# A change to a kernel

A Trainium2 kernel in raw Bass. Each change is traced through the code before it is run; then its result is given, and at the end why.

## The inputs

From the reference program:

~~~python
D_MODEL = 1024
BATCH = 1
SEQ = 256
DEPTH = 1
GRID_W = 64
CTX_LEN = 256
N_FOURIER_GROUPS = 4
FOURIER_GROUP_DIM = 128
FOURIER_WIDTH = N_FOURIER_GROUPS * FOURIER_GROUP_DIM
NA_HEADS = 8
HEAD_DIM = 64
NA_WIDTH = NA_HEADS * HEAD_DIM
IN_WIDTH = FOURIER_WIDTH + 3 * NA_WIDTH
WIN_ROWS = 8
WIN_COLS = 16
N_BRANCHES = 2
D_FF = 4 * D_MODEL
ROPE_THETA = 10000.0
NORM_EPS = 1e-6
N_MOD = 6
N_MEM = 256
ATT_HEADS = 4
ATT_WIDTH = ATT_HEADS * HEAD_DIM
CONV_WIDTH = 384
CONV_KERNEL = 31
CONV_PAD = CONV_KERNEL // 2
RWKV_HEADS = 6
RWKV_WIDTH = RWKV_HEADS * HEAD_DIM
MIX_WIDTH = ATT_WIDTH + CONV_WIDTH + RWKV_WIDTH
DECAY_RANK = 64
ICLR_RANK = 64
GATE_RANK = 128
RWKV_PROJ = 3 * RWKV_WIDTH + 2 * DECAY_RANK + 2 * ICLR_RANK + GATE_RANK
IN_PROJ = ATT_WIDTH + 2 * CONV_WIDTH + RWKV_PROJ
N_EXPERTS = 16
EXPERT_FF = 1024
CAPACITY_FACTOR = 2
LN_EPS = 1e-5
GN_EPS = 64e-5
L2_EPS = 1e-12
DECAY_SCALE = 0.606531
_drawn_inputs = setup_inputs
def setup_inputs(seed=0):
    out = dict(first_inputs(seed))
    for name, value in second_inputs(seed + 1).items():
        if name != "x":
            out[name + "_2"] = value
    return out
def setup_inputs(seed=0):
    import zlib
    import numpy as np
    out = dict(_drawn_inputs(seed))
    spreads = {}
    factors = {'norm1_g': 6.484,
     'norm2_g': 3.012,
     'q_norm_g': 8.0,
     'k_norm_g': 8.0,
     'rpb': 8.0,
     'norm_mem_g_2': 8.0,
     'conv_b_2': 8.0,
     'conv_ln_g_2': 15.42,
     'conv_ln_b_2': 64.0,
     'k_k_2': 26.538,
     'k_a_2': 2.788,
     'lnx_g_2': 19.476,
     'lnx_b_2': 64.0,
     'norm_ffn_g_2': 3.643,
     'r_k_2': 4.62}
    for name, (base, spread) in spreads.items():
        noise = np.random.default_rng([zlib.crc32(name.encode()), seed]).standard_normal(out[name].shape)
        drawn = base * np.exp(spread * noise) if base else spread * noise
        out[name] = __import__('jax').numpy.asarray(drawn.astype(out[name].dtype))
    for name, factor in factors.items():
        out[name] = (out[name] * factor).astype(out[name].dtype)
    return out
~~~

## The kernel

This version passes the check below. Parts that the changes do not touch are left out, as marked.

~~~python
from collections import deque
from contextlib import ExitStack
import numpy as np
import concourse.bass as bass
from concourse import mybir
F32 = mybir.dt.float32
F32R = mybir.dt.float32r
U8 = mybir.dt.uint8
ALU = mybir.AluOpType
ACT = mybir.ActivationFunctionType
AX = mybir.AxisListType
MUL, ADD, SUB = ALU.mult, ALU.add, ALU.subtract
DECAY = 0.606531
SLAB = 2048
NRING = 5
AR = 144 * 256
# ... lines 17 to 30 left out
    at, out = 0, {}
# ... lines 32 to 38 left out
def dense_order():
# ... lines 40 to 44 left out
    o += [("m1", s) for s in range(16)] + [("m2", s) for s in range(16)]
# ... lines 46 to 56 left out
HALVED = ("win", "gate", "fo", "ao", "wo", "m1", "m2", "win2")
# ... lines 58 to 69 left out
    def wait_ge(self, sem, value):
        if value > self.past.get(sem, 0):
            self.past[sem] = value
            self.e.wait_ge(sem, value)
# ... lines 74 to 82 left out
    def mark(self, what, key=None, n=1):
        v = self.count[what] = self.count.get(what, 0) + n
        assert not self.final or key is None or v <= self.known[what, key], (what, key)
        if not self.final:
            self.known[what, key] = v
        return self.sem(what), n
    def at(self, what, key):
        assert not self.final or (what, key) in self.known, (what, key)
        return self.sem(what), self.known.get((what, key), 0)
    def now(self, what):
        return self.sem(what), self.count[what]
# ... lines 94 to 98 left out
        self.of, self.before, self.outs, self.fulls = {}, {}, {}, {}
# ... lines 100 to 102 left out
    def take(self, key):
        assert key not in self.seen, key
        self.seen[key] = 0
        i = self.of[key] = self.turn.popleft()
        self.before[key] = self.due[i]
        return self.t[i]
    def free_at(self, key):
        return self.s_empty[self.of[key]], self.before[key]
    def fin(self, key, give=True):
        i = self.of[key]
        self.fills[i] += 1
        self.fulls[key] = self.fills[i]
        if give:
            self.give(key)
        return self.s_full[i], 1
# ... lines 118 to 121 left out
    def full(self, key):
        return self.s_full[self.of[key]], self.fulls[key]
# ... lines 124 to 128 left out
    def emptied(self, key, n=None):
        i = self.of[key] if key in self.of else 0
        if not self.final:
            return self.s_empty[i], 0
        return self.s_empty[i], self.before[key] + (n or self.outs[key])
def build(nc, xT, cT, memT, pack, bias, const, masks, w, out):
    ctx = ExitStack()
    with ctx:
        def sb(name, shape, dt=F32):
            return ctx.enter_context(nc.sbuf_tensor(name, shape, dt))
        def sem(name):
            return ctx.enter_context(nc.semaphore(name))
        packt = sb("packt", [128, PN])
        constt = sb("constt", [128, CN + NM // 4])
        maskt = constt[:, CN:CN + NM // 4].bitcast(U8)
        small = sb("small", [128, 820])
# ... lines 145 to 150 stand in the diff
        mark, at, now = tally.mark, tally.at, tally.now
        psum = Banks([ctx.enter_context(nc.psum_tensor(f"bank{i}", [128, 512], F32)) for i in range(8)], sem)
        full, emptied, out_of, fin = psum.full, psum.emptied, psum.out, psum.fin
        def pk(name):
            a, n = PO[name]
            return packt[:, a:a + n]
# ... lines 157 to 165 left out
        def region(kb, *dims):
            n = int(np.prod(dims))
            a = int(kb * 256)
            assert a + n <= AR, (kb, dims)
            v = arena[:, a:a + n]
            names = "abcd"[:len(dims)]
            if len(dims) > 1:
                v = v.rearrange(f"p ({' '.join(names)}) -> p {' '.join(names)}",
                                **{names[i]: dims[i] for i in range(len(dims))})
            return v
        def half(v):
            width = NRING * SLAB if v.name == "ring" else AR
            row, a = divmod(v.offset, width)
# ... lines 179 to 184 stand in the diff
            return v.rearrange("p a t -> p (a t)")
        def tiles(v):
            return v.rearrange("p c (i t) -> p (c i) t", i=2)
        ident, ones = cn("ident"), cn("ones")
        X = region(0, 8, 256)
        C = region(8, 8, 256)
# ... lines 191 to 215 left out
        CQ, SQ = region(116, 2, 64), region(116.5, 2, 64)
        CK, SK = region(117, 2, 64), region(117.5, 2, 64)
        RS = region(118, 512)
        RS2 = region(118, 256)
        KH = packt[:, N0:N0 + 512].rearrange("p (j t) -> p j t", j=2)
        VH = packt[:, N0 + 512:N0 + 1024].rearrange("p (j t) -> p j t", j=2)
        MG = C
        M2 = region(48, 4, 512)
        MGH = region(104, 8, 256)
        H = region(16, 8, 256)
        HH = region(8, 8, 256)
        SQ1 = region(32, 8, 256)
        MF = region(104, NM)
        A = region(32, 32, 256)
        AH = region(68, 32, 256)
        SQ3 = region(104, 8, 256)
        KH2, VH2 = region(64, 2, 256), region(66, 2, 256)
        MIX = region(8, 8, 256)
        PF = region(24, 12, 256)
        VAL = region(68, 3, 256)
        GA = region(80, 3, 256)
        RAW = region(83.5, 4, 258)
        P2 = region(96, 2, 512)
        PT2 = region(100, 2, 512)
# ... lines 240 to 283 left out
        mod = tiny(96).rearrange("p (m b) -> p m b", m=48)
# ... lines 285 to 288 left out
        gs2 = tiny(8)
# ... lines 290 to 301 left out
        bada = pk("bada")
        smu = pk("smu").rearrange("p (a c) -> p a c", a=2)
        wr = pk("wr").rearrange("p (k e) -> p k e", k=8)
        dn = cn("dftn").rearrange("p (s m t) -> p s m t", s=2, m=2)
        cw = pk("convw").rearrange("p (c k) -> p c k", c=3)
        lm = maskt[:, 0:LEVELS * 384].rearrange("p (l m) -> p l m", l=LEVELS)
        si = maskt[:, LEVELS * 384:LEVELS * 384 + 512].rearrange("p (d m) -> p d m", d=2)
        loaded = {n: (sem(f"s_{n}"), 16) for n in
                  ("pack", "id", "mem", "x", "c", "const", "pack2", "bias", "mask")}
        ring_at = [ring[:, i * SLAB:(i + 1) * SLAB] for i in range(NRING)]
# ... lines 312 to 315 left out
        slots += [(region(kb, SLAB), sem(f"s_r{kb}")) for kb in free_kb]
# ... lines 317 to 319 left out
        home = [0, 1] + [2 + g % NRING for g in range(ND - 2)]
        used = [2 + (ND - 2 + i) % NRING for i in range(NRING)]
        first = [used[0]] + list(range(7, 18)) + used[1:] + [18, 19]
        for j in range(len(EXPERT)):
            home.append(first[j] if j < len(first) else home[ND + j - len(first)])
# ... lines 325 to 338 left out
        def eat(x, key=None):
            if key is not None:
                ended[x] = ("full", key)
                return fin(key)
            ended[x] = ("own", x)
            return mark("eaten", x)
        LATE = STEP["win2", WIN2[1]]
        def hi_at(c):
            kb = (136, 120, 128)[c % 3] if c < LATE else (136, 72, 88)[(c - LATE) % 3]
# ... lines 348 to 359 left out
        def three(pairs):
            return [x for (ah, al), (bh, bl) in pairs for x in ((ah, bh), (ah, bl), (al, bh))]
        def both(v, *where):
            return [x[where] for x in v]
        ALL = slice(None)
# ... lines 365 to 381 left out
        def bank(key):
            return psum.t[psum.of[key]] if key in psum.of else psum.t[0]
# ... lines 384 to 387 left out
        def tensor(pe):
            e = pe.e
            def take(key):
                b = psum.take(key)
                pe.wait_ge(*psum.free_at(key))
                return b
            def dot(dst, pairs, start=True, stop=True):
                last = len(pairs) - 1
                for j, (l, r) in enumerate(pairs):
                    x = e.matmul(dst, l, r, start=start and j == 0, stop=stop and j == last)
                return x
# ... lines 399 to 403 left out
            def weight2(x, k):
                pe.wait_ge(*cut_done(STEP[x]))
                return hi_lo(x, k)
# ... lines 407 to 411 left out
            def warm(key, n):
                b = take(key)
                dot(b[:, 0:256], [(ident, constt[:, 0:256])] * n).then_inc(*out_of(key))
                psum.give(key)
            def ada(part, k0, n, b):
                for k in range(k0, k0 + n):
                    x = ("ada", 8 * part + k)
                    wv = weight(x, 4)
                    quarters(b, [c2v[:, k, :]] * 4, wv, k).then_inc(*eat(x, ("ada", part) if k == 7 else None))
# ... lines 421 to 438 left out
            dot(b[:, 0:256], [(ones, SQR[:, k, 0:256]) for k in range(8)]).then_inc(*fin(("xsq", 0)))
            wv = weight(("mk", 0), 8)
# ... lines 441 to 446 left out
            x.then_inc(*eat(("mk", 0), "kh"))
# ... lines 448 to 451 left out
            dot(b[:, 0:256], [(ones, SQR[:, k, 256:512]) for k in range(8)]).then_inc(*fin(("xsq", 1)))
            ada(0, 2, 2, ab)
            wv = weight(("mv", 0), 8)
# ... lines 455 to 458 left out
            x.then_inc(*eat(("mv", 0), "vh"))
            ada(0, 4, 4, ab)
            ada_turn(0, MR0)
            def first_slab(got):
                x = ("win", 4)
                wv = hi_lo(x, 8)
# ... lines 465 to 478 left out
                z.then_inc(*eat(x))
            def rows(what, names, n_tiles):
                keys = [(what, tl) for tl in range(n_tiles)]
                got = [take(key) for key in keys]
                for h, n in enumerate(names):
# ... lines 484 to 487 left out
                    wv = weight2(x, 8)
                    for tl in range(n_tiles):
                        z = dot(got[tl][:, h * 256:(h + 1) * 256],
                                three((hx(k, tl * 128, (tl + 1) * 128), both(wv, ALL, k)) for k in range(8)))
                        last = tl == n_tiles - 1
                        if h and last:
                            z.then_inc(*eat(x, keys[tl]))
                        elif h:
                            z.then_inc(*fin(keys[tl]))
                        elif last:
                            z.then_inc(*eat(x))
            def columns(x, key, y):
                wv = weight2(x, 8)
# ... lines 501 to 504 left out
                z.then_inc(*eat(x, key))
# ... lines 506 to 517 left out
            for m in range(2):
                for g2 in range(2):
                    pe.wait_ge(*emptied(("f", g2)))
                    b = take(("u", m, g2))
                    for j in range(2):
                        x = dot(b[:, j * 256:(j + 1) * 256],
                                [(FT[:, 2 * g2 + j, m * 128:(m + 1) * 128], cn("dftc"))])
                    x.then_inc(*fin(("u", m, g2)))
            for g2 in range(2):
# ... lines 527 to 530 left out
                for j in range(2):
                    x = dot(b[:, j * 256:(j + 1) * 256],
# ... lines 533 to 549 left out
            def weigh(u):
# ... lines 551 to 555 left out
                dot(b[:, 0:64], [(PT[:, u % 3, j * 128:(j + 1) * 128], V[:, j, h * 64:(h + 1) * 64])
# ... lines 557 to 581 left out
            for name, yv in (("fo", (YFH, YF)), ("ao", (YAH, YA))):
                for s in range(2):
                    x = (name, s)
                    wv = weight2(x, 4)
                    for i in range(2):
# ... lines 587 to 590 left out
                        for j in range(2):
                            col = (2 * i + j) * 128
                            z = dot(b[:, j * 256:(j + 1) * 256],
                                    three((both(wv, ALL, k, slice(col, col + 128)), [half(v[:, k, :]) for v in yv])
                                          for k in range(4)))
                        z.then_inc(*(eat(x, key) if i else fin(key)))
            nb = take("x1_sq")
            for s in range(4):
                x = ("wo", s)
                wv = weight2(x, 8)
                b = take(x)
                for j in range(2):
                    for k in range(8):
                        if k % 2 == 0:
                            pe.wait_ge(*at("mg_dve" if k > 3 else "mg_pool", ("lo", k // 2)))
                        z = dot(b[:, j * 256:(j + 1) * 256],
                                three([(both(wv, ALL, k, slice(j * 128, (j + 1) * 128)),
                                        (half(MGH[:, k, :]), half(MG[:, k, :])))]), k == 0, k == 7)
                z.then_inc(*eat(x, x))
# ... lines 610 to 615 left out
                norm_add("x1_sq", nb, SQ1, c)
            warm("warm1", 7)
            def by_h(x, lo):
                wv = weight2(x, 8)
                b = take(x)
                for j in range(2):
                    for k in range(8):
                        pe.wait_ge(*at(lo, k))
                        z = dot(b[:, j * 256:(j + 1) * 256],
# ... lines 625 to 632 stand in the diff
                wv = weight2(x, 16)
                if s % 2 == 0:
# ... lines 635 to 642 stand in the diff
                    norm_add("x2_sq", nb, SQ3, c - 1)
            pe.wait_ge(*at("sq3", 7))
            norm_add("x2_sq", nb, SQ3, 7)
            warm("warm2", 7)
            def in_step(s):
                by_h(("win2", s), "h2_lo")
            def key_norm():
                for n in range(2):
                    b = take(("kk", n))
                    for c in range((2, 1)[n]):
                        pe.wait_ge(*at("kk_sq", 2 * n + c))
                        x = dot(b[:, c * 256:(c + 1) * 256], [(cn("blk"), LW[:, 2 * n + c, :])])
                    x.then_inc(*fin(("kk", n)))
            def up(d):
                pe.wait_ge(*loaded["pack2"])
                for name, row in (("dup", 9), ("iup", 10)):
                    pe.wait_ge(*(at("wd", 0) if row == 9 else at("pf", 10)))
                    for c in range(3):
                        key = (name, d, c)
                        b = take(key)
                        dot(b[:, 0:256], [(pk(name)[64 * d:64 * d + 64, c * 128:(c + 1) * 128],
                                           PF[64 * d:64 * d + 64, row, :])]).then_inc(*fin(key))
            def mem_scores(h):
# ... lines 666 to 669 left out
                for q in range(2):
                    x = dot(b[:, q * 256:(q + 1) * 256],
# ... lines 672 to 679 left out
            def mem_weigh(h):
                pe.wait_ge(*emptied(("mp", h)))
                b = take(("mo", h))
                for q in range(2):
                    x = dot(b[:, q * 64:(q + 1) * 64],
# ... lines 685 to 732 left out
            def heads(key, pairs, apart):
                b = [take((*key, n)) for n in range(2)]
                for h in (0, 2, 4, 1, 3, 5):
                    if apart and h % 2:
                        pe.wait_ge(*at("even", (key, 2 if h < 4 else 4)))
                    x = dot(b[h // 4][:, (h % 4) * 128:(h % 4 + 1) * 128], pairs(h))
# ... lines 739 to 742 left out
            def batch(d, m, piece):
# ... lines 744 to 755 left out
                if piece == 0:
                    pe.wait_ge(*at("kr_pool", d))
                    pe.wait_ge(*at("bg", (d, 1)))
                    for p in range(3):
# ... lines 760 to 764 left out
                        for n in range(2):
                            kr, be, ga = operands(2 * p + n)
                            dot(bx[n][:, 128:384], [(be, flat(kr))]).then_inc(*fin(("bx", d, q, p, n)))
# ... lines 768 to 828 left out
            def out_first(c):
# ... lines 830 to 832 left out
                dot(b[:, 0:256], [(wo2(k, c), MIX[:, k, :]) for k in range(5)]).then_inc(
                    *(eat(("wo2", 0), ("xa", c)) if c == 7 else fin(("xa", c))))
            def out_rest(m, s):
# ... lines 836 to 841 left out
                x.then_inc(*(eat(("wo2", 3), ("x3", m, s)) if m == 0 and s == 3 else fin(("x3", m, s))))
            def route(m, piece):
# ... lines 844 to 854 left out
                dot(b[:, 0:16], [(X[:, k, where], wr[:, k, :]) for k in range(8)]).then_inc(*fin(("logit", m)))
# ... lines 856 to 887 left out
            def chain_d(i):
                if i in (9, 10):
# ... lines 890 to 892 left out
                    dot(b[:, 0:384], [(PF[:, 11, m * 128:(m + 1) * 128], pk("gup"))]).then_inc(*fin(("gup", m)))
# ... lines 894 to 928 left out
            def gate_up(ex):
                b = take(("gu", ex))
                for k in range(8):
                    x = ("gu", 8 * ex + k)
                    wv = weight(x, 4)
                    pe.wait_ge(*emptied(("xe", ex // 8, k // 2)))
                    quarters(b, [XE[:, k, ex * 32:(ex + 1) * 32]] * 4, wv, k).then_inc(
# ... lines 936 to 942 left out
            def down(g, fh):
                es_ = range(4 * g, 4 * g + 4)
                b = take(("ye", g, fh))
                for k in range(8):
# ... lines 947 to 951 left out
                    wv = weight(x, 4)
                    for ex in es_:
                        pe.wait_ge(*emptied(("hid", ex)))
                    quarters(b, [HID[:, ex % 8, k % 4, 32 * (k // 4):32 * (k // 4) + 32] for ex in es_], wv, k).then_inc(
# ... lines 956 to 993 left out
        def scalar(ac):
            e = ac.e
            def act(dst, src, func, bias=0.0, scale=1.0, accum=None):
                if accum is None:
                    return e.activation(dst, src, func, bias=bias, scale=scale)
                return e.activation(dst, src, func, bias=bias, scale=scale, accum_out=accum)
            def copy_out(key, dst, src, func=ACT.Copy, scale=1.0):
                ac.wait_ge(*full(key))
                act(dst, src, func, scale=scale).then_inc(*out_of(key))
            def two_blocks(key):
                return bank(key)[:, :].rearrange("p (j t) -> p j t", j=2)
            def cut(c):
# ... lines 1006 to 1009 left out
                act(half(hi_at(c)), slots[home[PLACE[x]]][0], ACT.Copy).then_inc(*mark("hi_act", c))
# ... lines 1011 to 1014 left out
            act(c2, pk("c2"), ACT.Tanh, scale=0.5).then_inc(*mark("c2_act", 0))
            ac.wait_ge(*loaded["mem"])
            for k in range(8):
                act(SQM[:, k, :], MEM[:, k, :], ACT.Square).then_inc(*mark("sqm", k))
            root("mem_sq", RS3, None)
            ac.wait_ge(*loaded["x"])
            act(SQR[:, :, 0:256], X, ACT.Square).then_inc(*mark("sqr", 0))
            root(("xsq", 0), RS[:, 0:256], None)
            copy_out("kh", KH, two_blocks("kh"))
            ac.wait_ge(*loaded["c"])
            act(SQR[:, :, 256:512], C, ACT.Square).then_inc(*mark("sqr", 1))
            root(("xsq", 1), RS[:, 256:512], None)
            copy_out("vh", VH, two_blocks("vh"))
# ... lines 1028 to 1031 left out
            for k in range(8):
                act(half(HXH[0][:, k, :]), HX[:, k, 0:256], ACT.Identity, scale=gs1[:, k, 0:1],
                    bias=mod[:, k, 0:1]).then_inc(*mark("hx_act", (0, k)))
            cut(1)
            cut(2)
            for k in range(8):
                act(half(HXH[1][:, k, :]), HX[:, k, 256:512], ACT.Identity, scale=gs1[:, k, 1:2],
                    bias=mod[:, k, 1:2]).then_inc(*mark("hx_act", (1, k)))
            def square_row(z):
                key = (("k", 0), ("k", 1), ("k", 2), ("k", 3), ("q", 0), ("q", 1))[z]
                ac.wait_ge(*full(key))
                act(QNR[:, z, :], bank(key)[:, :], ACT.Square).then_inc(*mark("nr_act", z))
# ... lines 1044 to 1055 left out
            for n in range(2):
                cut(8 + n)
                copy_out(("f", n), FT[:, 2 * n:2 * n + 2, :], two_blocks(("f", n)))
# ... lines 1059 to 1064 left out
            for g2 in range(2):
                ac.wait_ge(*full(("yf", g2)))
                act(half(YFH[:, 2 * g2:2 * g2 + 2, :]), two_blocks(("yf", g2)), ACT.Copy).then_inc(*mark("yf_act", g2))
            for u in range(18):
                if u < 16:
                    ac.wait_ge(*at("sc_dve", ("max", u)))
                    ac.wait_ge(*full(("yf", 1) if u < 3 else ("pt", u - 3)))
                    act(P[:, u % 3, :], bank(("s", u))[:, :], ACT.Exp, bias=stat[:, 0, u:u + 1],
                        accum=stat[:, 1, u:u + 1]).then_inc(*out_of(("s", u)))
                    s = u // 2
                    if u % 2 == 0:
                        copy_out(("g", s), TH[:, 2 * s:2 * s + 2, :], two_blocks(("g", s)), ACT.Tanh, 0.5)
# ... lines 1077 to 1093 left out
            for qt in range(2):
                ac.wait_ge(*full(("ya", qt)))
                act(half(YAH[:, :, qt * 128:(qt + 1) * 128]),
                    bank(("ya", qt))[:, :].rearrange("p (c t) -> p c t", c=4), ACT.Copy).then_inc(*mark("ya_act", qt))
            for c in (19, 20, 21):
                cut(c)
            for s in range(4):
                cut(22 + s)
                for c in (2 * s, 2 * s + 1):
                    ac.wait_ge(*emptied(("wo", s), 1 + c % 2))
                    if s == 0:
                        for g in range(8):
                            ac.wait_ge(*at("th", g))
                        ac.wait_ge(*at("gs", 2))
                        for n in range(4):
                            ac.wait_ge(*at("mg_dve" if n > 1 else "mg_pool", ("lo", n)))
                    act(SQ1[:, c, :], X[:, c, :], ACT.Square).then_inc(*mark("sq1", c))
                    act(H[:, c, :], X[:, c, :], ACT.Copy, scale=gs2[:, c:c + 1]).then_inc(*mark("xg", c))
            def high(k, bias, lo):
                ac.wait_ge(*at("h_dve", (lo, k)))
                act(half(HH[:, k, :]), H[:, k, :], ACT.Identity, bias=bias).then_inc(*mark("h_act", (lo, k)))
            root("x1_sq", RS2, None)
            ac.wait_ge(*full(("wo", 3)))
            for k in range(8):
# ... lines 1118 to 1127 stand in the diff
                if s % 2:
                    c = s // 2
                    ac.wait_ge(*emptied(("m2", 2, c)))
                    act(SQ3[:, c, :], X[:, c, :], ACT.Square).then_inc(*mark("sq3", c))
                    act(H[:, c, :], X[:, c, :], ACT.Copy, scale=pk("nmix")[:, c:c + 1]).then_inc(*mark("xg2", c))
            root("x2_sq", RS2, None)
            ac.wait_ge(*eaten(("m2", 15)))
            for k in range(8):
                high(k, 0.0, "h2_lo")
            ac.wait_ge(*eaten(("m2", 15)))
            def in_step(s):
                n = WIN2.index(s)
                if n == 0:
                    cut(58)
                    cut(59)
# ... lines 1143 to 1146 left out
                for j in range(2):
                    c = 2 * s + j
                    bv = bank(key)[:, j * 256:(j + 1) * 256]
                    if c < 2:
                        act(QH[:, c, :], bv, ACT.Copy).then_inc(*out_of(key))
                    elif c < 5:
                        act(VAL[:, c - 2, :], bv, ACT.Copy).then_inc(*out_of(key))
                    elif c < 8:
                        act(GA[:, c - 5, :], bv, ACT.Tanh, scale=0.5).then_inc(*out_of(key))
                    else:
# ... lines 1157 to 1159 left out
                        act(RAW[:, c % 4, 1:257], bv, ACT.Copy).then_inc(*out_of(key))
                        ac.wait_ge(*at("small_pool", "c0"))
                        act(PF[:, c, :], bv, ACT.Copy, scale=c0[:, c:c + 1]).then_inc(*out_of(key))
            def key_squares():
                for c in range(3):
                    ac.wait_ge(*at("key_dve", ("k", c)))
                    act(LW[:, c, :], KK[:, c, :], ACT.Square).then_inc(*mark("kk_sq", c))
            def key_root():
                ac.wait_ge(*emptied(("kk", 0)))
                ac.wait_ge(*emptied(("kk", 1)))
                act(flat(X1), flat(X1), ACT.Sqrt).then_inc(*mark("kk_root", 0))
            def key_rest():
# ... lines 1172 to 1174 left out
                act(PF[:, 11, :], PF[:, 11, :], ACT.Tanh, scale=0.5).then_inc(*mark("sg_act", 0))
            def up(d):
                for name, dst, b0 in (("dup", LW, 0), ("iup", AA, 6)):
# ... lines 1178 to 1182 left out
                    for c in range(3):
                        key = (name, d, c)
                        ac.wait_ge(*full(key))
                        act(dst[:, c, :], bank(key)[:, 0:256], ACT.Tanh, scale=0.5,
                            bias=hw[:, b0 + 3 * d + c:b0 + 3 * d + c + 1]).then_inc(*out_of(key))
            def exps(d):
                x1v, x2v = tiles(X1), tiles(LW)
                ac.wait_ge(*at("dec_dve", (d, "x1")))
                if d == 0:
                    act(BG[d][:, :, 1, :], x1v, ACT.Exp, scale=-1.0).then_inc(*mark("exps", (d, 2)))
# ... lines 1193 to 1195 left out
                else:
                    act(KR[d][:, :, 0, :], x1v, ACT.Exp, scale=-1.0).then_inc(*mark("exps", (d, 0)))
                    ac.wait_ge(*at("dec_dve", (d, "x2")))
                    act(KR[d][:, :, 1, :], x2v, ACT.Exp, scale=-1.0).then_inc(*mark("exps", (d, 1)))
# ... lines 1200 to 1202 left out
            def mem_exp(h):
# ... lines 1204 to 1206 left out
                for q in range(2):
                    act(P2[:, h % 2, q * 256:(q + 1) * 256], bank(("ms", h))[:, q * 256:(q + 1) * 256], ACT.Exp,
                        scale=0.125, bias=s2[:, 1, h, q:q + 1], accum=s2[:, 2, h, q:q + 1]).then_inc(*out_of(("ms", h)))
# ... lines 1210 to 1263 left out
            def group_norm(m, piece):
                if piece == 0:
                    ac.wait_ge(*at("gn_dve", (m, "centred")))
                    ac.wait_ge(*at("bonus", "p"))
                    act(GN[m], Y[:, m, :], ACT.Square).then_inc(*mark("gn_sq", m))
# ... lines 1269 to 1273 left out
            def route(m, piece):
                v = lambda n: rst[:, n, m:m + 1]
                if piece == 0:
                    for n in range(2):
# ... lines 1278 to 1281 left out
                        act(SCR, bank(("rx", m, n))[:, :], ACT.Square, accum=v(n)).then_inc(*mark("scr", (m, n)))
# ... lines 1283 to 1287 left out
                else:
                    for n in range(2):
                        ac.wait_ge(*at("rt_dve", (m, "rsq")))
                        ac.wait_ge(*y_full(0, 1))
                        act(half(XNH[:, m, n * 512:(n + 1) * 512]), bank(("rx", m, n))[:, :], ACT.Copy,
                            scale=v(0)).then_inc(*mark("xn_act", (m, n)))
# ... lines 1294 to 1311 left out
            def chain_c(i):
                if i == 35:
                    ac.wait_ge(*at("cv_dve", "centred"))
                    act(CSQ, CA, ACT.Square).then_inc(*mark("cv_sq", 0))
                elif i == 36:
                    root("cv_var", CR, None)
                elif i == 37:
                    ac.wait_ge(*at("cv_dve", ("ln", 2)))
                    act(CSQ, CA, ACT.Tanh, scale=0.5).then_inc(*mark("cv_sq", 1))
# ... lines 1321 to 1326 left out
            def gate_up_out(ex):
# ... lines 1328 to 1333 left out
                act(TMP[:, ex % 2, :, :], bank(("hid", ex))[:, :].rearrange("p (c n) -> p c n", c=4)[:, :, 0:64],
                    ACT.Tanh, scale=0.5).then_inc(*mark("gate_act", ex))
            for ex in range(17):
# ... lines 1337 to 1341 left out
                if ex and ex % 4 == 0:
                    g = ex // 4 - 1
                    for fh in range(2):
# ... lines 1345 to 1347 left out
                        if g == 3:
                            for c in range(4 * fh, 4 * fh + 4):
                                ac.wait_ge(*emptied(("cb", 3, c // 2)))
                                act(SQ4[:, c, :], X[:, c, :], ACT.Square).then_inc(*mark("sq4", c))
# ... lines 1352 to 1356 left out
        def vector(dv):
            e = dv.e
            def tt(dst, a, b, op):
                return e.tensor_tensor(dst, a, b, op)
# ... lines 1361 to 1364 left out
            def stt(dst, a, s, b, op0, op1):
                return e.scalar_tensor_tensor(dst, a, s, b, op0, op1)
            def two_blocks(key):
                return bank(key)[:, :].rearrange("p (j t) -> p j t", j=2)
            def cut(c):
# ... lines 1370 to 1373 left out
                tt(half(v), v, hi32(hi_at(c)), SUB).then_inc(*mark("lo_dve", c))
            def mean_eps(key, dst, scale, eps):
                dv.wait_ge(*full(key))
                ts(dst, bank(key)[:, 0:256], scale, eps, MUL, ADD).then_inc(*out_of(key))
# ... lines 1378 to 1382 left out
            ts(c2, c2, 0.5, 0.5, MUL, ADD).then_inc(*mark("c2_dve", "half"))
# ... lines 1384 to 1389 left out
            for k in range(8):
                stt(MEM[:, k, :], MEM[:, k, :], pk("nmem")[:, k:k + 1], RS3, MUL, MUL).then_inc(*mark("mem_n", k))
# ... lines 1392 to 1407 left out
            stt(gs1, mod[:, 8:16, :], 1.0, pk("n1").unsqueeze(2).to_broadcast([128, 8, 2]), ADD, MUL).then_inc(*mark("gs", 1))
            dv.wait_ge(*now("gs"))
            for k in range(8):
                x = HX[:, k, 0:256]
                dv.wait_ge(*at("hx_act", (0, k)))
                ts(x, x, gs1[:, k, 0:1], mod[:, k, 0:1], MUL, ADD).then_inc(*mark("hx_dve", k))
                dv.wait_ge(*now("hx_dve"))
                tt(half(x), x, hi32(HXH[0][:, k, :]), SUB).then_inc(*mark("hx_lo", (0, k)))
            cut(1)
            cut(2)
            for k in range(8):
                x = HX[:, k, 256:512]
                dv.wait_ge(*at("hc_pool", k))
                tt(half(x), x, hi32(HXH[1][:, k, :]), SUB).then_inc(*mark("hx_lo", (1, k)))
            def norm_rope(z):
# ... lines 1423 to 1428 left out
                e.tensor_reduce(r, nv, AX.X, ADD).then_inc(*mark("nr_dve", (z, "sum")))
# ... lines 1430 to 1457 left out
            for m in range(2):
                for g2 in range(2):
                    key = ("u", m, g2)
                    dv.wait_ge(*full(key))
                    e.tensor_copy(UC[:, m, 2 * g2:2 * g2 + 2, :], two_blocks(key)).then_inc(*out_of(key))
            for g2 in range(2):
                g = slice(2 * g2, 2 * g2 + 2)
                dv.wait_ge(*at("yf_act", g2))
                tt(half(YF[:, g, :]), two_blocks(("yf", g2)), hi32(YFH[:, g, :]), SUB).then_inc(*out_of(("yf", g2)))
            def scores(u):
# ... lines 1468 to 1471 left out
                tt(b[:, 0:256], b[:, 0:256], BIv[:, 2 * h + qt, :], ADD).then_inc(*mark("sc_dve", ("bias", u)))
                dv.wait_ge(*now("sc_dve"))
                e.tensor_reduce(stat[:, 0, u:u + 1], b[:, :], AX.X, ALU.max, negate=True).then_inc(*mark("sc_dve", ("max", u)))
# ... lines 1475 to 1498 left out
            stt(gs2, mod[:, 32:40, 0], 1.0, pk("n2"), ADD, MUL).then_inc(*mark("gs", 2))
            for qt in range(2):
                where = slice(qt * 128, (qt + 1) * 128)
                dv.wait_ge(*at("ya_act", qt))
                tt(half(YA[:, :, where]), bank(("ya", qt))[:, :].rearrange("p (c t) -> p c t", c=4), hi32(YAH[:, :, where]),
                   SUB).then_inc(*out_of(("ya", qt)))
            for n in range(4):
# ... lines 1506 to 1510 left out
                tt(MG[:, 2 * n:2 * n + 2, :], two_blocks(key), TH[:, 2 * n:2 * n + 2, :], MUL).then_inc(*out_of(key))
            for n in range(4):
                key, where = ("ao", 2, n), slice(2 * n, 2 * n + 2)
# ... lines 1514 to 1516 left out
                tt(m, two_blocks(key), TH[:, 8 + 2 * n:10 + 2 * n, :], MUL).then_inc(*out_of(key))
# ... lines 1518 to 1522 left out
                tt(half(MGH[:, where, :]), MG[:, where, :], m, ADD).then_inc(*mark("mg_dve", ("hi", n)))
                dv.wait_ge(*now("mg_dve"))
                tt(MG[:, where, :], MG[:, where, :], hi32(MGH[:, where, :]), SUB).then_inc(*mark("mg_dve", ("sub", n)))
                if n > 1:
                    dv.wait_ge(*now("mg_dve"))
                    tt(half(MG[:, where, :]), MG[:, where, :], m, ADD).then_inc(*mark("mg_dve", ("lo", n)))
            for s in range(4):
                key = ("wo", s)
                cut(22 + s)
                dv.wait_ge(*full(key))
                dv.wait_ge(*emptied(("mt", 1)))
                for j in range(2):
                    c = 2 * s + j
                    stt(X[:, c, :], bank(key)[:, j * 256:(j + 1) * 256], mod[:, 16 + c, 0:1], X[:, c, :], MUL,
                        ADD).then_inc(*out_of(key))
            def scaled(rs, shift, scaled_in, lo):
                for k in range(9):
                    if k < 8:
                        dv.wait_ge(*at(scaled_in, k))
                        tt(H[:, k, :], H[:, k, :], rs, MUL).then_inc(*mark("h_dve", (lo, k)))
                    if k >= 1:
                        x, h = H[:, k - 1, :], hi32(HH[:, k - 1, :])
                        dv.wait_ge(*at("h_act", (lo, k - 1)))
                        if shift is not None:
                            i = stt(half(x), x, shift[:, k - 1:k], h, ADD, SUB)
                        else:
                            i = tt(half(x), x, h, SUB)
                        i.then_inc(*mark(lo, k - 1))
            dv.wait_ge(*full(("mt", 2)))
            mean_eps("x1_sq", RS2, 1.0 / 1024, 1e-6)
            inverse("x1_sq", RS2)
            scaled(RS2, mod[:, 24:32, 0], "xg", "h_lo")
# ... lines 1555 to 1562 stand in the diff
                cut(42 + s)
                if s % 2:
# ... lines 1565 to 1571 stand in the diff
            dv.wait_ge(*eaten(("m2", 15)))
            def in_step(s):
                key = ("win2", s)
                if s < 4:
                    return
                for j in range(2):
                    c = 2 * s + j - 8
# ... lines 1579 to 1581 left out
                    stt(PF[:, c, :], r[:, 0:256], smu[:, 0, c:c + 1], PF[:, c, :], MUL, ADD).then_inc(*mark("pf", ("half", c)))
                    dv.wait_ge(*now("pf"))
                    stt(PF[:, c, :], r[:, 2:258], smu[:, 1, c:c + 1], PF[:, c, :], MUL, ADD).then_inc(*mark("pf", c))
            def key_scale():
                for c in range(3):
                    dv.wait_ge(*at("pf", 3 + c))
                    ts(KK[:, c, :], PF[:, 3 + c, :], pk("kk")[:, c:c + 1], None, MUL).then_inc(*mark("key_dve", ("k", c)))
            def key_norm():
                for n in range(2):
                    key, w_ = ("kk", n), (512, 256)[n]
                    dv.wait_ge(*full(key))
                    ts(flat(X1)[:, 512 * n:512 * n + w_], bank(key)[:, 0:w_], 1.0, 1e-12, MUL, ADD).then_inc(*out_of(key))
                dv.wait_ge(*at("kk_root", 0))
                e.reciprocal(flat(X1), flat(X1)).then_inc(*mark("key_dve", "inv"))
# ... lines 1596 to 1598 left out
            def decay_sums(d):
# ... lines 1600 to 1609 left out
                for c in range(3):
                    for m in range(2):
                        t = slice(m * 128, (m + 1) * 128)
# ... lines 1613 to 1615 left out
                for c in range(3):
                    ts(KD[d][:, c, :], AA[:, c, :], pk("ka")[:, c:c + 1], omka[:, c:c + 1], MUL, ADD).then_inc(
# ... lines 1618 to 1620 left out
                ts(hd, tiles(X1)[:, :, 127], 0.5, None, MUL).then_inc(*mark("dec_dve", (d, "half")))
            def decay_parts(d):
                hd = ht[:, d, :, :].rearrange("p c i -> p (c i)")
                dv.wait_ge(*at("dec_dve", (d, "half")))
                tt(tiles(X1), tiles(X1), hd.unsqueeze(2).to_broadcast([128, 6, 128]), SUB).then_inc(*mark("dec_dve", (d, "x1")))
                stt(AA, AA, -1.0, KK, MUL, MUL).then_inc(*mark("dec_dve", (d, "n")))
# ... lines 1627 to 1638 left out
            def mem_max(h):
                b = bank(("ms", h))[:, :].rearrange("p (q m) -> p q m", q=2)
                dv.wait_ge(*full(("ms", h)))
                e.tensor_reduce(s2[:, 0, h, :], b, AX.X, ALU.max).then_inc(*mark("ms_dve", ("raw", h)))
# ... lines 1643 to 1746 left out
            def group_norm(m, piece):
                y, tmp = Y[:, m, :], GN[m]
                yv, tv = (v.rearrange("p (h d) -> p h d", h=6) for v in (y, tmp))
                mu, rs = gst[:, m, 0, :], gst[:, m, 1, :]
                def wide(v):
                    return v.unsqueeze(2).to_broadcast([128, 6, 64])
                if piece == 0:
                    for n in range(2):
                        dv.wait_ge(*emptied(("y", 1 - m, 1, n)))
                    e.tensor_reduce(mu, yv, AX.X, ADD).then_inc(*mark("gn_dve", (m, "sum")))
# ... lines 1757 to 1760 left out
                elif piece == 1:
                    dv.wait_ge(*at("gn_sq", m))
                    e.tensor_reduce(rs, tv, AX.X, ADD).then_inc(*mark("gn_dve", (m, "sq")))
                    dv.wait_ge(*now("gn_dve"))
                    ts(rs, rs, 1.0 / 64, 64e-5, MUL, ADD).then_inc(*mark("gn_dve", (m, "var")))
                    inverse(("gn", m), rs)
                elif piece == 2:
                    tt(yv, yv, wide(rs), MUL).then_inc(*mark("gn_dve", (m, "n")))
# ... lines 1769 to 1773 left out
            def out_first(c):
                dv.wait_ge(*full(("xa", c)))
                tt(X[:, c, :], bank(("xa", c))[:, 0:256], X[:, c, :], ADD).then_inc(*out_of(("xa", c)))
# ... lines 1777 to 1922 left out
            def tt(dst, a, b, op):
                return e.tensor_tensor(dst, a, b, op)
# ... lines 1925 to 2199 left out
    at = np.where(d[None] < 32, (t // 64)[:, None], (t % 64)[:, None])
# ... lines 2201 to 2219 left out
def kernel(**inputs):
# ... lines 2221 to 2233 left out
    pk = {
# ... lines 2235 to 2252 left out
    bias = a["rpb"][0][:, dr[:, None, :, None], dc[None, :, None, :]].reshape(8, 2, 128, 256)
    bias = np.ascontiguousarray(bias.transpose(2, 0, 1, 3).reshape(128, 4096))
# ... lines 2255 to 2278 left out
~~~

## The check

Each version is built for the chip and then run in the instruction-level simulator with its race detector on. The run must end, and the outputs must be finite and agree with the reference within bounds. A version can fail by a data race, a semaphore race, a deadlock, NaN or inf, wrong values, a read of memory that it has not written, or a refusal by the build. The simulator fills memory that was never written with NaN and refuses most reads of bytes that still belong to an earlier tile.

## Change 1, to the kernel above

~~~diff
--- before.py
+++ after.py
@@ -145,6 +145,12 @@
         with ExitStack() as names:
             halved = [names.enter_context(nc.sbuf_tensor(f"half{i}", [128, SLAB], F32R))
                       for i in range(NRING + AR // SLAB)]
+        with ExitStack() as names:
+            spans, end = {}, -NRING * 8
+            for kb0, kb1 in ((8, 24), (32, 100)):
+                names.enter_context(nc.sbuf_tensor(f"gap{kb0}", [128, (kb0 - end) * 256], F32))
+                spans[kb0] = names.enter_context(nc.sbuf_tensor(f"span{kb0}", [128, (kb1 - kb0) * 256], F32R))
+                end = kb1
         ring = sb("ring", [128, NRING * SLAB])
         arena = sb("arena", [128, AR])
         tally = Tally(sem)
@@ -179,6 +185,12 @@
             assert v.ap[0][0] == width
             return bass.AP(halved[a // SLAB + (0 if v.name == "ring" else NRING)], row * SLAB + a % SLAB,
                            [(SLAB, v.ap[0][1])] + list(v.ap[1:]))
+        def beside(hi, lo):
+            row, a = divmod(hi.offset, AR)
+            kb0 = max(kb for kb in spans if kb * 256 <= min(a, lo.offset % AR))
+            t = spans[kb0]
+            return bass.AP(t, row * t.shape[1] + a - kb0 * 256, [[t.shape[1], hi.ap[0][1]], [lo.offset - hi.offset, 2],
+                                                                list(hi.ap[1])])
         def hi32(v):
             return half(v).bitcast(F32)
         def flat(v):
@@ -625,8 +637,20 @@
                                 three([(both(wv, ALL, k, slice(j * 128, (j + 1) * 128)),
                                         (half(HH[:, k, :]), half(H[:, k, :])))]), k == 0, k == 7)
                 z.then_inc(*eat(x, x))
+            def pass2(b, wv, k, at_col, yh, yl, first, last):
+                hi, lo = both(wv, ALL, k, at_col)
+                e.matmul(b[:, :], hi, beside(yh, yl), start=first, stop=False)
+                return e.matmul(b[:, 256:512], lo, half(yh), start=False, stop=last)
             for s in range(16):
-                by_h(("m1", s), "h_lo")
+                x = ("m1", s)
+                wv = weight2(x, 8)
+                for j in range(2):
+                    key = ("m1", s, j)
+                    b = take(key)
+                    for k in range(8):
+                        pe.wait_ge(*at("h_lo", k))
+                        z = pass2(b, wv, k, slice(j * 128, (j + 1) * 128), HH[:, k, :], H[:, k, :], k == 0, k == 7)
+                    z.then_inc(*(eat(x, key) if j else fin(key)))
             nb = take("x2_sq")
             for s in range(16):
                 x, c = ("m2", s), s // 2
@@ -635,8 +659,9 @@
                     b = take(("m2", 2, c))
                 for n in range(8):
                     pe.wait_ge(*at("a_lo", 8 * (s % 2) + n))
-                z = dot(b[:, 0:256], three((both(wv, ALL, k), [half(v[:, 16 * (s % 2) + k, :]) for v in (AH, A)])
-                                           for k in range(16)), s % 2 == 0, s % 2 == 1)
+                for k in range(16):
+                    n = 16 * (s % 2) + k
+                    z = pass2(b, wv, k, ALL, AH[:, n, :], A[:, n, :], n == 0, n == 31)
                 z.then_inc(*eat(x, ("m2", 2, c) if s % 2 else None))
                 if s % 2 and c:
                     pe.wait_ge(*at("sq3", c - 1))
@@ -1118,10 +1143,13 @@
                 high(k, mod[:, 24 + k, 0:1], "h_lo")
             for s in range(16):
                 cut(26 + s)
-                ac.wait_ge(*full(("m1", s)))
-                act(A[:, 2 * s:2 * s + 2, :], two_blocks(("m1", s)), ACT.Relu).then_inc(*mark("relu", s))
-                ac.wait_ge(*emptied(("m1", s)))
-                act(half(AH[:, 2 * s:2 * s + 2, :]), A[:, 2 * s:2 * s + 2, :], ACT.Copy).then_inc(*mark("a_hi", s))
+                av = A[:, 2 * s:2 * s + 2, :]
+                ac.wait_ge(*emptied(("m1", s, 1)))
+                act(av, av, ACT.Relu).then_inc(*mark("relu", s))
+                ac.wait_ge(*now("relu"))
+                act(av, av, ACT.Square).then_inc(*mark("relu", ("sq", s)))
+                ac.wait_ge(*now("relu"))
+                act(half(AH[:, 2 * s:2 * s + 2, :]), av, ACT.Copy).then_inc(*mark("a_hi", s))
             ac.wait_ge(*at("mask_pool", 0))
             for s in range(16):
                 cut(42 + s)
@@ -1555,8 +1583,12 @@
             for s in range(16):
                 cut(26 + s)
                 av = A[:, 2 * s:2 * s + 2, :]
-                dv.wait_ge(*at("relu", s))
-                tt(av, av, two_blocks(("m1", s)), MUL).then_inc(*out_of(("m1", s)))
+                for j in range(2):
+                    b = bank(("m1", s, j))
+                    dv.wait_ge(*full(("m1", s, j)))
+                    e.tensor_copy(av[:, j, :], b[:, 0:256]).then_inc(*mark("a_sum", ("half", s, j)))
+                    dv.wait_ge(*now("a_sum"))
+                    tt(av[:, j, :], b[:, 256:512], av[:, j, :], ADD).then_inc(*out_of(("m1", s, j)))
                 dv.wait_ge(*at("a_hi", s))
                 tt(half(av), av, hi32(AH[:, 2 * s:2 * s + 2, :]), SUB).then_inc(*mark("a_lo", s))
             for s in range(16):
@@ -1565,7 +1597,10 @@
                     c = s // 2
                     key = ("m2", 2, c)
                     dv.wait_ge(*full(key))
-                    stt(X[:, c, :], bank(key)[:, 0:256], mod[:, 40 + c, 0:1], X[:, c, :], MUL, ADD).then_inc(*out_of(key))
+                    for j in range(2):
+                        stt(X[:, c, :], bank(key)[:, j * 256:(j + 1) * 256], mod[:, 40 + c, 0:1], X[:, c, :], MUL,
+                            ADD).then_inc(*out_of(key))
+                        dv.wait_ge(*emptied(key, j + 1))
             mean_eps("x2_sq", RS2, 1.0 / 1024, 1e-6)
             inverse("x2_sq", RS2)
             scaled(RS2, None, "xg2", "h2_lo")
~~~

### Trace

1. The diff, hunk by hunk.
 - Allocation: `gap8`, `span8`, `gap32`, `span32` are made and released before `ring` and `arena`, as `halved` is.
 - `beside(hi, lo)`: a two-block F32R view through a span.
 - PE m1: keys `("m1", s, j)`, so two banks per slab, with `pass2` in place of `by_h`.
 - PE m2: `pass2` into the whole bank `("m2", 2, c)`.
 - ACT m1: relu, square and copy on `av`, on semaphores `relu` and `a_hi`.
 - DVE m1: a copy and an add per half, on the new semaphore `a_sum`.
 - DVE m2: two `stt` into `X[:, c, :]`, two outs per key.

2. Do the spans lie over the arena? A unit is 256 floats. `end = -40`, and the ring is 5*2048 = 40*256 floats. `gap8` is (8+40) = 48 units and ends at arena unit 8. `span8` is 16 units, 8 to 24. `gap32` is 8 units and `span32` is 68 units, 32 to 100. The total is 140 units, under ring plus arena at 184. All sizes are multiples of 1 KiB, and `halved` rests on the same stack order. The addresses match.

3. `beside` for m1, k=0: HH starts at 8*256 = 2048 and H at 4096. `kb0` is 8, the offset is 0 and the block step is 2048. At k=7 the offset is 1792; the second block starts at 3840 and ends at 4095, inside width 4096. For m2, n=0: AH starts at 68*256, A at 32*256, the minimum gives `kb0 = 32`, the offset is 36*256 = 9216 and the block step -9216, so the lo block starts at 0. At n=31 the hi block starts at 67*256 = 17152 and ends at 17407, inside 17408; the lo block starts at 7936. Dim 0 steps one row of the span, and the later dims stay in the row, which is what the Trainium skill's SBUF page demands. The step -9216 fits 16 bits. The order is hi block first, lo block second.

4. Is the `pass2` matmul legal? The moving operand is 2*256 = 512 columns, and the output is 512 fp32 = 2048 bytes, one bank. Both meet the limits exactly. Stationary slices are 128 columns: `slice(j*128, ...)` of 256 for m1, `ALL` of 128 for m2. All operands are F32R, and the bytes read were written through `half(...)`.

5. Arithmetic and flags. The first matmul gives hi*yh in columns 0:256 and hi*yl in 256:512. The second adds lo*yh to 256:512. The sum of the halves is the old `three`. In m1, k=0 starts over all 512 columns, setting every written bit; the second has `start=False` and adds. Nothing restarts the bank in between. In m2, s=0 covers n=0..15 and s=1 covers n=16..31, so `n == 0` starts once and `n == 31` stops once per c; s=14 and s=15 repeat this for c=7. The wide matmul never carries stop, so columns 0:256 are read without a stop of their own. By the skill's PSUM page the stop flag has no observable effect on hardware, and hardware allows a synchronised read in the middle of a group. The values are complete when the last matmul signals, as matmuls complete in order.

6. Bank turn in m1. Each j takes one bank and `fin` or `eat` gives it back, one DVE out per key. With eight banks, slab s reuses banks from about slab s-4. DVE empties j=0 then j=1 and needs nothing from a later slab, apart from `cut(26 + s)`. The interior of `cut` and the slab numbering are left out. If it waits for the end of a slab up to s, that slab's PE work needs only banks emptied about four slabs before. No cycle shows.

7. Names: `full(("m1", s))` and `emptied(("m1", s))` vanish at each printed use. `ended[("m1", s)]` becomes `("full", ("m1", s, 1))`, the last matmul of the slab, so both column halves of the weight are eaten. `by_h` keeps its own user in `win2`. The Pool section is left out.

8. DVE m1 at s=0: wait `full(("m1",0,0))`, copy columns 0:256 to `av[:,0,:]`, `a_sum`=1, wait 1, add columns 256:512. Each instruction has one PSUM input. Then j=1 with `a_sum`=2. At s=15 the values are 31 and 32. The read-after-write on `av` is closed by `dv.wait_ge(*now("a_sum"))`.

9. ACT m1: it waits only `emptied(("m1", s, 1))`, yet its relu reads `av[:,0,:]` too. Can the j=0 add still be open? It went to DVE before the j=1 copy. DVE then waits for that copy's completion on `a_sum` before issuing the j=1 add, whose completion ACT awaits. The skill calls the VectorE queue strict FIFO, and the next op does not start until the pipe empties absent an unheld start. With a completed copy and then a completed add behind it, the j=0 add is done. This rests on engine completion order rather than its own semaphore, so some risk stays with how the detector models it.

10. ACT chain: relu in place, `now("relu")`, square in place, `now("relu")`, then the copy into AH, `a_hi`. This gives relu(x)^2, equal to the old relu(x)*x. DVE subtracts after `at("a_hi", s)`, so ACT's reads of `av` are over, and `a_lo` still marks the lo half. PE's m2 waits `a_lo` for all 8 slabs of its half, which cover AH as well, since `a_lo` follows `a_hi`.

11. DVE is now the first writer of A, where ACT was. Units 32 to 40 were SQ1, read by `x1_sq`. DVE's `mean_eps` waited for that bank's full. Units 48 to 56 were M2: Pool's reads end with `mg_pool`, which PE waited on in wo, and ACT before SQ1. ACT's other early waits (`th`, `gs`) reach DVE through `at("h_act", ("h_lo", k))`, then `full(("m1",0,0))`. Other aliases of units 32 to 64 lie in lines left out, but everything ACT knew before `high` reaches DVE the same way.

12. ACT lost `full(("m1", s))`. Its new wait on the DVE out implies that full for j=1, and PE order implies j=0. AH's overwrite is at least as late as before.

13. DVE m2: `X = b0*mod + X`, wait `emptied(key, 1)`, `X = b1*mod + X`, wait `emptied(key, 2)`. That is the sum times the gate. ACT's `emptied(("m2", 2, c))` uses `outs[key]`, now 2, so SQ3 and H read the finished X. PE's next take of that bank likewise waits for both outs, from counts gathered in the earlier pass.

14. Weighing: no certain fault appears. The riskiest new access is ACT's relu of `av[:,0,:]` behind only `emptied(("m1", s, 1))`; it closes through DVE order with `dv.wait_ge(*now("a_sum"))`. Next come the negative block step and the missing stop on columns 0:256, both within the stated rules. The forecast is a pass.

Verdict before the run: it passes the check (chance of passing: 77 in 100).

### Result

The version read memory that it had not written, or went out of bounds.

~~~text
RuntimeError: Attempt to read data for sbuf tensor span8 (id: 33) accessed memory that's potentially conflicting with
  - half6 (line 146, 
~~~

## Trying a fix

The message refuses a read named `span8` over bytes that `half6` (allocated at line 146) wrote last; it is cut after that line number. In `half`, arena units 8 to 16, which hold `HH`, map to `halved[5 + 1]`. ACT's `high` writes `half(HH[:, k, :])`, and the first m1 matmul reads the same bytes through `beside`. Equal addresses and an equal dtype do not make the names one tensor. `H` behind `half7` has the same fault, and so has m2's read of `A` and `AH`. Each byte's last writer and every F32R reader need one tensor. Mapping inside `half` supplies that for all four, and for `hi32`. As a precaution `span32` ends at 104, since 100 would split the 2048-float tensor over 96 to 104, so a view there could change owner.

~~~diff
--- before.py
+++ after.py
@@ -148,5 +148,5 @@
         with ExitStack() as names:
             spans, end = {}, -NRING * 8
-            for kb0, kb1 in ((8, 24), (32, 100)):
+            for kb0, kb1 in ((8, 24), (32, 104)):
                 names.enter_context(nc.sbuf_tensor(f"gap{kb0}", [128, (kb0 - end) * 256], F32))
                 spans[kb0] = names.enter_context(nc.sbuf_tensor(f"span{kb0}", [128, (kb1 - kb0) * 256], F32R))
@@ -184,6 +184,9 @@
             row, a = divmod(v.offset, width)
             assert v.ap[0][0] == width
-            return bass.AP(halved[a // SLAB + (0 if v.name == "ring" else NRING)], row * SLAB + a % SLAB,
-                           [(SLAB, v.ap[0][1])] + list(v.ap[1:]))
+            t, a0 = halved[a // SLAB + (0 if v.name == "ring" else NRING)], a - a % SLAB
+            for kb, span in spans.items():
+                if v.name != "ring" and kb * 256 <= a < kb * 256 + span.shape[1]:
+                    t, a0 = span, kb * 256
+            return bass.AP(t, row * t.shape[1] + a - a0, [(t.shape[1], v.ap[0][1])] + list(v.ap[1:]))
         def beside(hi, lo):
             row, a = divmod(hi.offset, AR)
~~~

Every `half` write in units 8 to 24 and 32 to 104 now belongs to the span that `beside` reads, and other F32R reads there use the same name. The allocation totals 48 + 16 + 8 + 72 = 144 units, under 184. Left-out code that takes a `halved` tensor directly would break. The first fault may also have hidden one in the m1 handoff, where ACT waits only for the second half's add. A pass is likelier than not. Chance of passing: 77 in 100.

The patched version was refused by the build.

~~~text
DOES NOT COMPILE: (TensorTensor: I-7302)Source Kernel "kernel:"File "kernel.py",line 1391 [INTERNAL_ERROR] [NCC_IBIR228] State buffer allocation failed: total size of tensors that need to be allocated in state buffer to execute I-7302 exceeds state buffer per-partition capacity.
Total accessed bytes per partition: 237576
Tensor details:
arena: 147456 Bytes per Partition and total of: 18874368 Bytes in SB
span32: 73728 Bytes per Partition and total of: 9437184 Bytes in SB
span8: 16384 Bytes per Partition and total of: 2097152 Bytes in SB
SB partition size: 229376
[cut]
~~~

### A second try, on top of the first

The first patch fell short: it cured nothing the check could reach, because mapping every `half` view was too broad. The build now refuses a VectorE TensorTensor that names three tensors: `arena` 147456, `span32` 73728 and `span8` 16384 bytes. They sum to 237568 of the 237576 reported, over the partition's 229376, although the spans lie over the arena. The instruction is not named beyond its tool line; it is likely a `cut` or an earlier stage whose operands fall in both spans. No m1 or m2 step needs both. So `half` goes back, and a new `spanned` serves only `HH`, `H`, `AH` and `A`: their writers, the low-part reads, `pass2` and `by_h`, which reads `HH` and `H` again for win2. `span32` ends at 100 again, because no other view uses it.

~~~diff
--- before.py
+++ after.py
@@ -148,5 +148,5 @@
         with ExitStack() as names:
             spans, end = {}, -NRING * 8
-            for kb0, kb1 in ((8, 24), (32, 104)):
+            for kb0, kb1 in ((8, 24), (32, 100)):
                 names.enter_context(nc.sbuf_tensor(f"gap{kb0}", [128, (kb0 - end) * 256], F32))
                 spans[kb0] = names.enter_context(nc.sbuf_tensor(f"span{kb0}", [128, (kb1 - kb0) * 256], F32R))
@@ -184,9 +184,11 @@
             row, a = divmod(v.offset, width)
             assert v.ap[0][0] == width
-            t, a0 = halved[a // SLAB + (0 if v.name == "ring" else NRING)], a - a % SLAB
-            for kb, span in spans.items():
-                if v.name != "ring" and kb * 256 <= a < kb * 256 + span.shape[1]:
-                    t, a0 = span, kb * 256
-            return bass.AP(t, row * t.shape[1] + a - a0, [(t.shape[1], v.ap[0][1])] + list(v.ap[1:]))
+            return bass.AP(halved[a // SLAB + (0 if v.name == "ring" else NRING)], row * SLAB + a % SLAB,
+                           [(SLAB, v.ap[0][1])] + list(v.ap[1:]))
+        def spanned(v):
+            row, a = divmod(v.offset, AR)
+            kb0 = max(kb for kb in spans if kb * 256 <= a)
+            t = spans[kb0]
+            return bass.AP(t, row * t.shape[1] + a - kb0 * 256, [(t.shape[1], v.ap[0][1])] + list(v.ap[1:]))
         def beside(hi, lo):
             row, a = divmod(hi.offset, AR)
@@ -639,10 +641,10 @@
                         z = dot(b[:, j * 256:(j + 1) * 256],
                                 three([(both(wv, ALL, k, slice(j * 128, (j + 1) * 128)),
-                                        (half(HH[:, k, :]), half(H[:, k, :])))]), k == 0, k == 7)
+(spanned(HH[:, k, :]), spanned(H[:, k, :])))]), k == 0, k == 7)
                 z.then_inc(*eat(x, x))
             def pass2(b, wv, k, at_col, yh, yl, first, last):
                 hi, lo = both(wv, ALL, k, at_col)
                 e.matmul(b[:, :], hi, beside(yh, yl), start=first, stop=False)
-                return e.matmul(b[:, 256:512], lo, half(yh), start=False, stop=last)
+                return e.matmul(b[:, 256:512], lo, spanned(yh), start=False, stop=last)
             for s in range(16):
                 x = ("m1", s)
@@ -1140,5 +1142,5 @@
             def high(k, bias, lo):
                 ac.wait_ge(*at("h_dve", (lo, k)))
-                act(half(HH[:, k, :]), H[:, k, :], ACT.Identity, bias=bias).then_inc(*mark("h_act", (lo, k)))
+                act(spanned(HH[:, k, :]), H[:, k, :], ACT.Identity, bias=bias).then_inc(*mark("h_act", (lo, k)))
             root("x1_sq", RS2, None)
             ac.wait_ge(*full(("wo", 3)))
@@ -1153,5 +1155,5 @@
                 act(av, av, ACT.Square).then_inc(*mark("relu", ("sq", s)))
                 ac.wait_ge(*now("relu"))
-                act(half(AH[:, 2 * s:2 * s + 2, :]), av, ACT.Copy).then_inc(*mark("a_hi", s))
+                act(spanned(AH[:, 2 * s:2 * s + 2, :]), av, ACT.Copy).then_inc(*mark("a_hi", s))
             ac.wait_ge(*at("mask_pool", 0))
             for s in range(16):
@@ -1573,10 +1575,10 @@
                         tt(H[:, k, :], H[:, k, :], rs, MUL).then_inc(*mark("h_dve", (lo, k)))
                     if k >= 1:
-                        x, h = H[:, k - 1, :], hi32(HH[:, k - 1, :])
+                        x, h = H[:, k - 1, :], spanned(HH[:, k - 1, :]).bitcast(F32)
                         dv.wait_ge(*at("h_act", (lo, k - 1)))
                         if shift is not None:
-                            i = stt(half(x), x, shift[:, k - 1:k], h, ADD, SUB)
+                            i = stt(spanned(x), x, shift[:, k - 1:k], h, ADD, SUB)
                         else:
-                            i = tt(half(x), x, h, SUB)
+                            i = tt(spanned(x), x, h, SUB)
                         i.then_inc(*mark(lo, k - 1))
             dv.wait_ge(*full(("mt", 2)))
@@ -1594,5 +1596,5 @@
                     tt(av[:, j, :], b[:, 256:512], av[:, j, :], ADD).then_inc(*out_of(("m1", s, j)))
                 dv.wait_ge(*at("a_hi", s))
-                tt(half(av), av, hi32(AH[:, 2 * s:2 * s + 2, :]), SUB).then_inc(*mark("a_lo", s))
+                tt(spanned(av), av, spanned(AH[:, 2 * s:2 * s + 2, :]).bitcast(F32), SUB).then_inc(*mark("a_lo", s))
             for s in range(16):
                 cut(42 + s)
~~~

The widest instruction that uses a span is now the `a_lo` subtraction: `arena` 147456 plus `span32` 69632 is 217088 bytes, under 229376. No printed instruction names both spans. Each byte that `beside` reads is written through the same span, and `by_h` follows for win2. The risks are a left-out reader that still takes `HH` or `H` through `half`, and the m1 handoff, which the simulator has not yet reached. A pass is likelier than not. Chance of passing: 77 in 100.

The patched version passed the check.

The run confirms that giving each byte's last write and its F32R reads one tensor name, with both spans kept, satisfies the build and the simulator; it was not run on a chip. The engines use the same addresses as before, so the patch only quiets the check. It gives up nothing, and no other printed place needs mending. The second cause's "mapping every `half` view" is false: only views starting in units 8 to 24 and 32 to 104 were mapped. "Cured nothing the check could reach" was never tested, since the build refused first. "The widest instruction" is a tie with ACT's copy into `AH`. Its "likely a `cut` or an earlier stage" guesses at left-out lines.

## Why change 1 failed

The deciding rule comes from the first message and the stated check: bytes are read under the tensor that wrote them last. The kernel before the change kept to it by using `half(...)` on both sides.

The build's rule is separate: it adds the full sizes of all tensors that one instruction names, even where they overlap.

Names do not exist on a chip, and the addresses were right. By the code, only the checker objects.

The trace in hindsight. Step 2 asked only whether addresses agree: "The addresses match." Step 4 then stated the fatal fact, "the bytes read were written through `half(...)`", and took it as a legality check on F32R. It was assumed that an equal address makes an alias readable. Asking who writes under the name `span8` gives no line at all in the failing version, and the same holds for `span32` in m2.

Step 9 leaned on queue order for the j=0 add. The patched version keeps that wait, `emptied(("m1", s, 1))`, and passed, so the detector accepts the order; a simulator pass does not prove it on a chip. The sums of steps 2 and 3 hold: 140 of 184 units, and last elements 4095 and 17407. Step 14's "no certain fault appears" and its forecast of a pass are false; it ranked the read-name question nowhere.

To carry over. When a change adds a new overlapping tensor to view existing bytes, check not only the addresses but under which tensor each byte was last written. In this simulator a read under a name other than the one that last wrote them can be refused, even where the address arithmetic is right. Check also the summed sizes of the tensors that one instruction names, because the build counts overlapping ones in full.
